# Transformer block: stick-breaking and chunked attention, gated convolution, SiLU feed-forward

A Trainium2 kernel in Tile, and a series of changes to it. Each change is traced through the code, then its result is given.

The kernel normalises token rows, transposes them into fp16 high and low halves, and projects them in three-matmul products on TensorE; ScalarE and VectorE evacuate PSUM, and queries, keys and values go out to DRAM tiles. `weave` interleaves two streams of work: `fill`, which traces projections and whose yielded costs advance `clock[0]`, and the attention pieces in `line`, which count down a wait beat by beat and move one generator step when it runs out. Work put off with `later` is traced when the clock reaches its time, and `done` holds a head back until its projections are stored. PSUM is split into the rings `acc`, `sc`, `tp` and `av`, and during `weave` `bank` makes sure that an old tile's readers are traced before a new tile takes its place. After `weave`, the feed-forward halves run with `stream.paced` set to False, and tracked dependencies and slot releases order everything.

## The inputs

The reference program's inputs, by name, type and shape:

~~~text
x: float32 [1, 2048, 1024]
attn_norm_w: float32 [1, 1024]
w_in: float32 [1, 1024, 3072]
q_norm_w: float32 [1, 64]
k_norm_w: float32 [1, 64]
rel_bias: float32 [1, 8, 257]
conv_w: float32 [1, 3, 256]
out_norm_w: float32 [1, 1024]
w_out: float32 [1, 1024, 1024]
ffn_norm_w: float32 [1, 1024]
w_gate: float32 [1, 1024, 2816]
w_up: float32 [1, 1024, 2816]
w_down: float32 [1, 2816, 1024]
~~~

## The kernel

This version passes the check below. Parts that the changes do not touch are left out, as marked.

~~~python
from contextlib import ExitStack
from itertools import chain, islice
import concourse.bass as bass
import concourse.tile as tile
from concourse import mybir
from concourse._compat import with_exitstack
from concourse.masks import make_identity
F32 = mybir.dt.float32
F32R = mybir.dt.float32r
F16 = mybir.dt.float16
BF16 = mybir.dt.bfloat16
I32 = mybir.dt.int32
AF = mybir.ActivationFunctionType
ALU = mybir.AluOpType
AX = mybir.AxisListType
D = 1024
KT = D // 128
HD = 64
EPS = 1e-6
NEG = -1e30
NEVER = -1e37
WSC = float(2 ** 14)
DOWN = float(2 ** -15)
GRP = 512
CW = 640
def run_all(steps):
    for _ in steps:
        pass
def f32(ap):
    return ap.bitcast(F32)
@with_exitstack
def trunk(ctx: ExitStack, tc: tile.TileContext, x, anw, w_in, qnw, knw, biasx, conv_w, onw, w_out,
          fnw, w_gate, w_up, w_down, out):
    nc = tc.nc
    NTOK = x.shape[0]
    NB = NTOK // 128
    NG = NTOK // GRP
    DFF = w_gate.shape[1]
    NF = DFF // 128
    HALVES = [list(range(NG - 1, NG // 2 - 1, -1)), list(range(NG // 2 - 1, -1, -1))]
    HT = NTOK // 2
    MUL = nc.vector
    SH_T = ("k c", dict(k=KT))
    SH_N = ("k c", dict(k=4))
    SH_QK = ("k s c", dict(k=4, s=2))
    consts = ctx.enter_context(tc.tile_pool(name="consts", bufs=1))
    hp = ctx.enter_context(tc.tile_pool(name="hp", bufs=1))
    wp = ctx.enter_context(tc.tile_pool(name="wp", bufs=8))
    xp = ctx.enter_context(tc.tile_pool(name="xp", bufs=6))
    sp = ctx.enter_context(tc.tile_pool(name="sp", bufs=4))
    dp = ctx.enter_context(tc.tile_pool(name="dp", bufs=1, space=bass.MemoryType.DRAM))
    ps = ctx.enter_context(tc.tile_pool(name="ps", bufs=1, space=bass.MemoryType.PSUM))
    ident = consts.tile([128, 128], F32, name="ident")
    make_identity(nc, ident)
    ones = consts.tile([128, 128], BF16, name="ones")
    nc.vector.memset(ones, 1.0)
    identb = consts.tile([128, 128], BF16, name="identb")
    make_identity(nc, identb)
    never = consts.tile([128, 128], BF16, name="never")
# ... lines 60 to 62 left out
    zero = consts.tile([128, 1], F32, name="zero")
    nc.vector.memset(zero, 0.0)
    nw = consts.tile([128, 2], F32, name="nw")
    cw = consts.tile([128, 2, 3], F32, name="cw")
    qks = consts.tile([128, 3], F32, name="qks")
    halo = consts.tile([128, 2, 2], F32, name="halo")
    nc.vector.memset(halo, 0.0)
    ydr = [dp.tile([128, D], F32, name=f"ydr{t}") for t in range(NB)]
    x1d = [dp.tile([128, D], F32, name=f"x1d{t}") for t in range(NB)]
    ynd = [dp.tile([128, D], F32, name=f"ynd{t}") for t in range(NB)]
    class Bank:
        rings = {}
        def __init__(self):
            self.done = False
            self.piece = running[0]
            self.force = None
        def read(self, what):
            def once():
                if not self.done:
                    self.done = True
                    what()
            self.force = once
            return once
    running = [None]
    def bank(name, bufs, cols=512):
        ring = Bank.rings.setdefault(name, [])
        if len(ring) == bufs:
            old = ring.pop(0)
            while not old.done:
                old.force() if old.force is not None else advance(old.piece)
        ring.append(Bank())
        return ps.tile([128, cols], F32, name=name, tag=name, bufs=bufs), ring[-1]
    def acc():
        return bank("acc", 2)
    def sc1():
        return bank("sc", 3)
    def tpb():
        return bank("tp", 2)
    def advance(p):
        before, running[0] = running[0], p
        wait = next(p[1], "over")
        running[0] = before
        if wait == "over":
            line.remove(p)
            traced[p[2]] -= 1
        else:
            p[0] = wait or 1
    line = []
    traced = [None, None]
    def small(n, name, dt=F32):
        return sp.tile([128, n], dt, name=name, tag=f"{name}{n}", bufs=4)
# ... lines 114 to 135 left out
    C_QA, C_KA, C_VA = 0, 256, 512
    C_QB, C_KB, C_VB = 768, 768 + 512, 768 + 1024
    C_GB = 768 + 1536
    def block(key):
        def cols(w, k, c, n):
            return [(lambda v: v, w[:, k, c:c + n])]
# ... lines 142 to 161 left out
    DS = {}
    INV = {}
    def descale(key, i):
        ds, one = DS[key]
        return ds[:, 0:1] if one else ds[:, i:i + 1]
    class Weights:
        def __init__(self, plan):
            self.plan = plan
            self.raw, self.ready, self.steps = {}, {}, {}
            self.at = 0
            self.paced = True
        def load(self, n):
            if n >= len(self.plan) or n in self.raw or n in self.ready or self.plan[n] in wd:
                return
            shape, one, gain, srcs = block(self.plan[n])
            tiles = []
            for unit in srcs:
                raw = wp.tile([128, D], F32, name="wr", tag="wr", bufs=4)
                rv = raw.rearrange(f"p ({shape[0]}) -> p {shape[0]}", **shape[1])
                for put, src in unit:
                    nc.sync.dma_start(put(rv), src)
                tiles.append(raw)
            self.raw[n] = tiles
        def split(self, n):
            if n >= len(self.plan) or n in self.ready:
                return
            key = self.plan[n]
            if key in wd and n not in self.raw:
                made = []
                for t in wd[key]:
                    w = wp.tile([128, 2, D], F16, name="w16", tag="w16")
                    nc.sync.dma_start(w, t)
                    made.append(w)
                self.ready[n] = made
                return
            self.load(n)
            shape, one, gain, srcs = block(key)
            tiles = self.raw.pop(n)
            self.ready[n] = made = []
            m = len(tiles)
            c = 1 if one else m
            ss = small(2, "ws", BF16)
            for i, raw in enumerate(tiles):
                with nc.allow_low_precision(reason="a bound, to a factor of two"):
                    nc.scalar.activation(junk(), raw, AF.Square, accum_out=ss[:, i:i + 1])
            yield 3.0
            o, bk = tpb()
            if one:
                for i in range(m):
                    nc.tensor.matmul(o[:, 0:1], ones, ss[:, i:i + 1], start=i == 0, stop=i == m - 1)
            else:
                nc.tensor.matmul(o[:, 0:m], ones, ss[:, 0:m], start=True, stop=True)
            t = small(2, "wt")
            sc = small(2, "wsc")
            nc.vector.tensor_scalar(t[:, :c].bitcast(I32), o[:, :c].bitcast(I32), 24, None,
                                    op0=ALU.logical_shift_right)
            nc.vector.tensor_scalar(sc[:, :c].bitcast(I32), t[:, :c].bitcast(I32), -1.0, 204.0,
                                    op0=ALU.mult, op1=ALU.add)
            nc.vector.tensor_scalar(sc[:, :c].bitcast(I32), sc[:, :c].bitcast(I32), 23, None,
                                    op0=ALU.logical_shift_left)
            ds = consts.tile([128, 2], F32, name=f"ds{len(DS)}")
            nc.vector.reciprocal(ds[:, :c], sc[:, :c])
            nc.vector.tensor_scalar(ds[:, :c], ds[:, :c], INV[gain], None, op0=ALU.mult)
            bk.done = True
            DS[key] = ds, one
            wd[key] = [dp.tile([128, 2, D], F16, name=f"wd{len(wd)}_{i}") for i in range(m)]
            for i, raw in enumerate(tiles):
                yield 1.5
                w = wp.tile([128, 2, D], F16, name="w16", tag="w16")
                nc.scalar.activation(raw, raw, AF.Copy, scale=sc[:, 0:1] if one else sc[:, i:i + 1])
                nc.scalar.copy(w[:, 0, :], raw)
                nc.gpsimd.tensor_tensor(w[:, 1, :], raw, w[:, 0, :], ALU.subtract)
                nc.sync.dma_start(wd[key][i], w)
                made.append(w)
        def start(self, n, after=0.0):
            self.steps[n] = self.split(n)
            if self.paced:
                later(after, lambda: self.more(n))
            else:
                run_all(self.steps[n])
        def more(self, n):
            after = next(self.steps[n], None)
            if after is not None:
                later(after, lambda: self.more(n))
        def get(self, key):
            n = self.at
            assert self.plan[n] == key, (key, self.plan[n])
            self.at += 1
            if n not in self.steps:
                self.steps[n] = self.split(n)
            run_all(self.steps[n])
            self.load(n + 1)
            self.start(n + 1, 2.0)
            self.load(n + 2)
            shape = SH_T if block(key)[0] is SH_T else SH_N
            v = f"p ({shape[0]}) -> p {shape[0]}"
            return [tuple(w[:, j, :].rearrange(v, **shape[1]) for j in range(2)) for w in self.ready.pop(n)]
    def load_down(f, low):
        raw = wp.tile([128, D], F32, name="wr", tag="wr", bufs=4)
        nc.sync.dma_start(raw, w_down[f * 128:(f + 1) * 128, :])
        hi = wp.tile([128, D], F32R, name="wh", tag="w16")
        nc.scalar.copy(hi, raw)
        lo = wp.tile([128, D], F32R, name="wl", tag="w16")
        low.tensor_tensor(lo, raw, f32(hi), ALU.subtract)
        return hi, lo
    def hcols(g):
        return hp.tile([128, KT, GRP], F16, name=f"hh{g % len(HALVES[0])}"), \
            hp.tile([128, KT, GRP], F16, name=f"hl{g % len(HALVES[0])}")
# ... lines 270 to 277 left out
            def parts(pk=p.rearrange("p (k c) -> p k c", k=4), ks=ks):
                nc.scalar.copy(hh[:, ks, cs], pk)
                nc.vector.tensor_tensor(hl[:, ks, cs], pk, hh[:, ks, cs], ALU.subtract)
# ... lines 281 to 283 left out
    GS = {}
    def gain_row(key):
        w = {"a": anw, "o": onw, "f": fnw}[key]
        gt = xp.tile([128, D], F32, name="gain", tag="gain", bufs=1)
        nc.sync.dma_start(gt, bass.AP(tensor=w.tensor, offset=w.offset, ap=[[0, 128], [1, D]]))
        if key not in GS:
            gs = consts.tile([128, 2], F32, name=f"gs{key}")
# ... lines 291 to 302 left out
    def junk():
        return xp.tile([128, D], BF16, name="junk", tag="junk", bufs=1)
    def rms_rows(tiles, gain):
        a = small(2, "sa")
        for i, xt in enumerate(tiles):
            nc.scalar.activation(junk(), xt, AF.Square, accum_out=a[:, i:i + 1])
        yield 0.0
        nc.vector.tensor_scalar(a, a, -0.5 / D, -0.5 * EPS, op0=ALU.mult, op1=ALU.add)
        r = rsqrt(a, 2, "rr")
        for i, xt in enumerate(tiles):
            nc.vector.scalar_tensor_tensor(xt, xt, r[:, i:i + 1], gain, op0=ALU.mult, op1=ALU.mult)
        yield 0.0
    def mm3(o, sh, sl, mh, ml, n, cost=0.65):
        for k in range(n):
            nc.tensor.matmul(o, sh(k), mh(k), start=(k == 0), stop=False)
            nc.tensor.matmul(o, sh(k), ml(k), start=False, stop=False)
            nc.tensor.matmul(o, sl(k), mh(k), start=False, stop=(k == n - 1))
            yield cost
    VS = {}
    ZS = {}
    kd, qd = [{(p, i, j): dp.tile([128, HT], F16, name=f"{n}d{p}_{i}{j}")
               for p in range(6) for i in range(2) for j in range(2)} for n in "kq"]
    vd = {(h, i): dp.tile([128, HT // 128, 4, 2, HD], F16, name=f"vd{h}_{i}")
          for h in range(0, 12, 4) for i in range(2)}
    def where(g):
        return (0, (g - NG // 2) * GRP) if g >= NG // 2 else (1, g * GRP)
    def late_consts():
# ... lines 330 to 333 left out
        row = consts.tile([128, 128], F32, name="nwr")
# ... lines 335 to 352 left out
    class Rows:
        def __init__(self, H, groups, fetch, norm=None):
            self.H, self.fetch, self.norm = H, fetch, norm
            self.todo = [(g, t) for g in groups for t in (0, 2)]
            self.made = set()
            self.got = {}
            self.patient = False
        def get(self, g, t):
            if (g, t) not in self.got:
                self.got[g, t] = [self.fetch(g, b) for b in (t, t + 1)]
            return self.got[g, t]
        def ahead(self):
            if self.todo:
                g, t = self.todo.pop(0)
                if t == 0:
                    self.H[g] = hcols(g)
                tiles = self.get(g, t)
                if t == 0:
                    self.get(g, 2)
                if self.norm is not None:
                    yield from self.norm(tiles)
                for b, xt in zip((t, t + 1), tiles):
                    yield from to_T(xt, *self.H[g], b)
                del self.got[g, t]
                self.made.add((g, t))
        def need(self, g, t):
            while (g, t) not in self.made:
                yield from self.ahead()
        def beside(self, steps):
            more = iter(()) if self.patient else self.ahead()
            self.patient = False
            for i, c in enumerate(steps):
                yield c
                if i % 4 == 3:
                    yield from islice(more, 1)
            yield from more
    def normed(key):
        gain = []
        def norm(tiles):
            if not gain:
                gain.append(gain_row(key))
            yield from rms_rows(tiles, gain[0])
        return norm
    def x_rows(H, groups):
        def fetch(g, b):
            xt = xp.tile([128, D], F32, name="xt", tag="xt")
            r0 = g * GRP + b * 128
            nc.sync.dma_start(xt, x[r0:r0 + 128, :])
            return xt
        return Rows(H, groups, fetch, normed("a"))
    def y_rows(H, groups):
        def fetch(g, b):
            yt = xp.tile([128, D], F32, name="yt", tag="xt")
            nc.sync.dma_start(yt, ynd[g * 4 + b])
            return yt
        return Rows(H, groups, fetch)
    def behind(what):
        if stream.paced:
            later(0.8, what)
        else:
            what()
    def proj_T(H, groups, u, use, between=None):
        wh, wl = u
        for g in groups:
            hh, hl = H[g]
            if between is not None and g == groups[-1]:
                yield from between()
            o, bk = acc()
            yield from mm3(o, lambda k: wh[:, k, :], lambda k: wl[:, k, :], lambda k: hh[:, k, :],
                           lambda k: hl[:, k, :], KT)
            behind(bk.read(lambda g=g, o=o: use(g, o)))
    def proj_N(H, groups, units, use, prep=None):
        for g in groups:
            hh, hl = H.get(g, (None, None))
            for t in range(0, 4, 2):
                if prep is not None:
                    yield from prep.need(g, t)
                    hh, hl = H[g]
                o, bk = acc()
                steps = chain.from_iterable(
                    mm3(o[:, s * 256:(s + 1) * 256], lambda k, cs=cs: hh[:, k, cs],
                        lambda k, cs=cs: hl[:, k, cs], lambda k: units[k // 4][0][:, k % 4],
                        lambda k: units[k // 4][1][:, k % 4], KT, 0.33)
                    for s, cs in ((s, slice((t + s) * 128, (t + s + 1) * 128)) for s in range(2)))
                yield from prep.beside(steps) if prep is not None else steps
                behind(bk.read(lambda g=g, t=t, o=o: use(g, t, o)))
    def put_parts(src, pair, g, d, scale):
        half, c = where(g)
        st = ap.tile([128, 2, 520], F16, name="st", tag="w2")[:, :, :GRP]
        nc.scalar.activation(st[:, 0, :], src, AF.Copy, scale=scale)
        nc.vector.scalar_tensor_tensor(st[:, 1, :], src, scale, st[:, 0, :], op0=ALU.mult, op1=ALU.subtract)
        for part in range(2):
            nc.sync.dma_start(d[pair, half, part][:, c:c + GRP], st[:, part, :])
    def v_block(H, groups, W, c0, head0, prep=None):
        units = W.get(("v", c0))
        if head0 not in VS:
            vs = consts.tile([128, 1], F32, name=f"vs{head0}")
            nc.vector.tensor_scalar(vs, descale(("v", c0), 0), 1.0 / (DOWN * WSC), None, op0=ALU.mult)
            for h in range(4):
                VS[head0 + h] = vs
        def use(g, t, o):
            st = ap.tile([128, 2, 4, 2, HD], F16, name="vst", tag="vst")
            ov = o.rearrange("p (n d) -> p n d", d=HD)
            sv = st.rearrange("p b h a d -> p (b h) a d")
            nc.scalar.activation(sv[:, :, 0, :], ov, AF.Copy, scale=DOWN)
            nc.vector.scalar_tensor_tensor(sv[:, :, 1, :], ov, DOWN, sv[:, :, 0, :],
                                           op0=ALU.mult, op1=ALU.subtract)
            hf, c = where(g)
            b = c // 128 + t
            nc.sync.dma_start(vd[head0, hf][:, b:b + 2], st)
        yield from proj_N(H, groups, units, use, prep)
    def stick_qk(H, groups, W, pair):
        key = ("qk", pair)
        u = W.get(key)
        if pair not in ZS:
            zs = consts.tile([128, 2], F32, name=f"zs{pair}")
            nc.vector.tensor_tensor(zs[:, 0:1], descale(key, 0), descale(key, 1), ALU.mult)
            nc.vector.tensor_scalar(zs[:, 0:1], zs[:, 0:1], HD ** -0.5 / DOWN ** 2, 1e-30, op0=ALU.mult,
                                    op1=ALU.max)
            nc.vector.tensor_scalar(zs[:, 1:2], zs[:, 0:1], -1.0, None, op0=ALU.mult)
            ZS[pair] = zs
        for i, d in enumerate((kd, qd)):
            yield from proj_T(H, groups, u[i], lambda g, o, i=i, d=d: put_parts(o, pair, g, d, DOWN))
    def chunk_qk(H, groups, W, pair):
        units = W.get(("cqk", pair))
        qk = {}
        qa = []
        def use(g, t, o):
            s = ap.tile([128, 512], F32, name="qk", tag="w2")
            nc.scalar.activation(s, o, AF.Copy, scale=descale(("cqk", pair), 0))
            sq = ap.tile([128, 520], F32, name="qs", tag="w2")
            nc.gpsimd.tensor_tensor(sq[:, :512], s, s, ALU.mult)
            if t == 0:
                qa.append(small(16, "qa"))
            a = qa[-1]
            nc.vector.reduce_sum(a[:, 4 * t:4 * t + 8], sq[:, :512].rearrange("p (n d) -> p n d", d=HD),
                                 axis=AX.X)
            qk[t] = s
            if t == 2:
                nc.vector.tensor_scalar(a, a, -0.5 / HD, -0.5 * EPS, op0=ALU.mult, op1=ALU.add)
                r = rsqrt(a, 16, "qr")
                for b in (0, 2):
                    sv = qk[b].rearrange("p (n d) -> p n d", d=HD)
                    rb = r[:, 4 * b:4 * b + 8, None]
                    nc.gpsimd.tensor_tensor(sv, sv, rb.to_broadcast([128, 8, HD]), ALU.mult)
                for w in range(2):
                    later(9.0 + 4.0 * w, lambda w=w, both=dict(qk): finish(g, w, both))
        def finish(g, w, both):
            tp, bk = tpb()
            for b in range(4):
                src = both[b // 2 * 2][:, (b % 2) * 256 + w * 128:(b % 2) * 256 + w * 128 + 128]
                nc.tensor.transpose(tp[:, b * 128:(b + 1) * 128], src, ident)
            put_parts(tp, 2 + pair, g, (qd, kd)[w], nw[:, w:w + 1])
            bk.done = True
        yield from proj_N(H, groups, units, use)
    def conv_block(H, groups, W, b, between=None):
        HC = {}
        GB = {}
        def use_gc(g, o):
            gc = ap.tile([128, 520], F32, name="gc", tag="w2")
            nc.scalar.activation(gc[:, :512], o, AF.Copy, scale=descale(("cx", b), 0))
            HC[g] = gc
        def use_xc(g, o):
# ... lines 516 to 520 left out
            t1 = ap.tile([128, 520], F32, name="t1", tag="w2")
            nc.vector.tensor_scalar(t1[:, :512], hc[:, 0:512], cw[:, b, 2:3], None, op0=ALU.mult)
            nc.vector.scalar_tensor_tensor(t1[:, :512], hc[:, 1:513], cw[:, b, 1:2], t1[:, :512],
                                           op0=ALU.mult, op1=ALU.add)
            nc.vector.scalar_tensor_tensor(t1[:, :512], hc[:, 2:514], cw[:, b, 0:1], t1[:, :512],
                                           op0=ALU.mult, op1=ALU.add)
            GB[g] = t1
        def use_gb(g, o):
            t1 = GB[g]
            nc.vector.scalar_tensor_tensor(t1[:, :512], o, descale(("cb", b), 0), t1[:, :512],
                                           op0=ALU.mult, op1=ALU.mult)
            later(3.0, lambda: finish(g, t1))
        def finish(g, t1):
            tp, bk = tpb()
            for i in range(4):
                nc.tensor.transpose(tp[:, i * 128:(i + 1) * 128], t1[:, i * 128:(i + 1) * 128], ident)
            yc = ap.tile([128, 520], F32, name="yc", tag="w2")
            nc.scalar.copy(yc[:, :512], tp)
            bk.done = True
            for i in range(4):
                nc.sync.dma_start(ydr[g * 4 + i][:, 768 + 128 * b:896 + 128 * b], yc[:, i * 128:(i + 1) * 128])
        u = W.get(("cx", b))
        yield from proj_T(H, groups, u[0], use_gc)
        yield from proj_T(H, groups, u[1], use_xc)
        yield from proj_T(H, groups, W.get(("cb", b))[0], use_gb, between)
    def turned(src, n):
        wh = ap.tile([128, CW], F16, name="wth", tag="wth")
        wl = ap.tile([128, CW], F16, name="wtl", tag="wtl")
        parts = [(0, 3), (3, 5)] if n == 5 else [(0, n)]
        tps = []
        for b0, b1 in parts:
            tps.append(tpb())
            for b in range(b0, b1):
                nc.tensor.transpose(tps[-1][0][:, (b - b0) * 128:(b - b0 + 1) * 128],
                                    src[:, b * 128:(b + 1) * 128], ident)
        yield
        for (tp, bk), (b0, b1) in zip(tps, parts):
            nc.scalar.activation(wh[:, b0 * 128:b1 * 128], tp[:, :(b1 - b0) * 128], AF.Copy, scale=WSC)
        yield
        for (tp, bk), (b0, b1) in zip(tps, parts):
            bk.done = True
            s = slice(b0 * 128, b1 * 128)
            nc.vector.scalar_tensor_tensor(wl[:, s], tp[:, :(b1 - b0) * 128], WSC, wh[:, s], op0=ALU.mult,
                                           op1=ALU.subtract)
        return wh, wl
    def weighted(av, wh, wl, vs, first, last):
        n = len(vs)
        def high(i):
            nc.tensor.matmul(av, wh[:, i * 128:(i + 1) * 128], vs[i], start=first and i == 0,
                             stop=last and i == n - 1 > 0)
        high(0)
        for i, v in enumerate(vs):
            nc.tensor.matmul(av[:, :HD], wl[:, i * 128:(i + 1) * 128], v[:, 0, :], start=False,
                             stop=last and n == 1)
        for i in range(1, n):
            high(i)
    def put_y(T, head, av, f):
        av, bk = av
        yield
        bk.done = True
        u = ap.tile([128, 2 * HD], F32, name="yu", tag="yu")
        nc.scalar.activation(u, av, AF.Copy, scale=f)
        yield
        nc.gpsimd.tensor_tensor(u[:, :HD], u[:, :HD], u[:, HD:], ALU.add)
        nc.sync.dma_start(ydr[T][:, head * HD:(head + 1) * HD], u[:, :HD])
    def scores(Q, cols, K, k0, n, diagonal=False):
        q1, q2 = Q
        z, bk = sc1()
        kc = K[:, k0:k0 + n]
        nc.tensor.matmul(z[:, :n], q1[:, cols], kc, start=True, stop=False)
        if diagonal:
            nc.tensor.matmul(z[:, :128], identb, never, start=False, stop=False)
        nc.tensor.matmul(z[:, :n], q2[:, cols], kc, start=False, stop=True)
        return z[:, :n], bk
    def open_av():
        return bank("av", 1, 2 * HD)
    def stick_tile(T, head, K, k0, Q, V, cols):
        state = {}
        def piece(b, n):
            N = n * 128
            def steps():
                z, bk = scores(Q, cols, K, (b - k0) * 128, N, b == T)
                yield
                bk.done = True
                be = ap.tile([128, CW], F32, name="be", tag="be")
                if b == T:
                    state["re"] = ap.tile([128, NB * 128 + 8], F32, name="re", tag="re")
                    nc.gpsimd.memset(state["re"][:, 0:1], 1.0)
                e = state["re"][:, (b - T) * 128:(b - T) * 128 + N + 1]
                re = e[:, 1:N + 1]
                nc.scalar.activation(re, z, AF.Sigmoid, scale=ZS[head // 2][:, 1:2])
                nc.scalar.activation(be[:, :N], z, AF.Sigmoid, scale=ZS[head // 2][:, 0:1])
                yield
                nc.vector.tensor_tensor_scan(re, re, zero.to_broadcast([128, N]),
                                             1.0 if b == T else e[:, 0:1], ALU.mult, ALU.add)
                MUL.tensor_tensor(be[:, 0:N], be[:, 0:N], e[:, 0:N], ALU.mult)
                yield 5
                w = yield from turned(be, n)
                yield 5
                if b == T:
                    state["av"] = open_av()
                av = state["av"]
                weighted(av[0], *w, [V[:, b + i - k0] for i in range(n)], b == T, b + n == NB)
                if b + n == NB:
                    yield from put_y(T, head, av, VS[head])
            return steps(), n
        b = T
        while b < NB:
            n = min(4, NB - b)
            yield piece(b, n)
            b += n
    def chunk_tile(T, head, K, k0, Q, V, cols, bias):
        n = min(5, NB - T)
        c0 = (T - k0) * 128
        def steps():
            s = ap.tile([128, CW], F32, name="s", tag="be")
            parts = [(0, 320), (320, 320)] if n == 5 else [(0, n * 128)]
            m = small(2, "m")
            zs = [scores(Q, cols, K, c0 + a, w) for a, w in parts]
            yield
            for i, ((z, bk), (a, w)) in enumerate(zip(zs, parts)):
                bk.done = True
                nc.vector.tensor_tensor_reduce(s[:, a:a + w], z, bias[:, a:a + w], 1.0, NEG, ALU.add,
                                               ALU.max, m[:, i:i + 1])
            nm = small(1, "nm")
            other = m[:, 1:2] if len(parts) == 2 else m[:, 0:1]
            nc.vector.tensor_scalar(nm, m[:, 0:1], other, qks[:, 2:3], op0=ALU.max, op1=ALU.mult)
            yield
            tot = small(1, "tot")
            nc.scalar.activation(s[:, :n * 128], s[:, :n * 128], AF.Exp, bias=nm, scale=qks[:, 1:2],
                                 accum_out=tot)
            yield 2
            f = small(1, "f")
            nc.vector.reciprocal(f, tot)
            nc.vector.tensor_tensor(f, f, VS[head], ALU.mult)
            yield 3
            w = yield from turned(s, n)
            yield 5
            av = open_av()
            weighted(av[0], *w, [V[:, T + b - k0] for b in range(n)], True, True)
            yield from put_y(T, head, av, f)
        yield steps(), n
    def attend(half, groups, head):
        k0 = min(groups) * 4
        stick = head < 4
        more = 0 if half == 0 else (HT if stick else 512)
        K = ap.tile([128, HT + more], F16, name="k", tag="k")
        V = ap.tile([128, (HT + more) // 128, 2, HD], F16, name="v", tag="v")
        rows = slice(head % 2 * 64, head % 2 * 64 + 64)
        for j in range(2):
            at = slice(j * 64, j * 64 + 64)
            nc.sync.dma_start(K[at, :HT], kd[head // 2, half, j][rows, :])
            if more:
                nc.sync.dma_start(K[at, HT:], kd[head // 2, 0, j][rows, :more])
        nc.sync.dma_start(V[:, :HT // 128], vd[head // 4 * 4, half][:, :, head % 4])
        if more:
            nc.sync.dma_start(V[:, HT // 128:], vd[head // 4 * 4, 0][:, :more // 128, head % 4])
        if not stick:
            bias = ap.tile([128, CW], F32, name="bias", tag="bias")
            nc.sync.dma_start(bias, biasx[head - 4])
            nc.gpsimd.tensor_scalar(bias, bias, qks[:, 0:1], None, op0=ALU.mult)
            nc.gpsimd.memset(bias[0:64, 576:640], NEG)
            nc.gpsimd.memset(bias[64:128, 0:64], NEG)
        for g in groups:
            c = where(g)[1]
            q1 = ap.tile([128, GRP], F16, name="q1", tag="q")
            q2 = ap.tile([128, GRP], F16, name="q2", tag="q")
            for j in range(2):
                src = qd[head // 2, half, j][rows, c:c + GRP]
                for i, q in enumerate((q1, q2)):
                    at = (i + j) % 2 * 64
                    nc.sync.dma_start(q[at:at + 64, :], src)
            for t in range(3, -1, -1):
                T = g * 4 + t
                cols = slice(t * 128, (t + 1) * 128)
                if stick:
                    yield from stick_tile(T, head, K, k0, (q1, q2), V, cols)
                else:
                    yield from chunk_tile(T, head, K, k0, (q1, q2), V, cols, bias)
    def y_fetch(T):
        yt = xp.tile([128, D], F32, name="yt", tag="xt")
        nc.sync.dma_start(yt, ydr[T])
        return yt
    def y_norm(T, yt, gain, tmp):
        a = small(16, "ya")
        for i in range(2):
            sq = tmp()[:, :512]
            nc.scalar.activation(sq, yt[:, i * 512:(i + 1) * 512], AF.Square)
            nc.vector.reduce_sum(a[:, 8 * i:8 * i + 8], sq.rearrange("p (n d) -> p n d", d=HD), axis=AX.X)
        nc.vector.tensor_scalar(a, a, -0.5 / HD, -0.5 * EPS, op0=ALU.mult, op1=ALU.add)
        r = rsqrt(a, 16, "yr")
        yv = yt.rearrange("p (n d) -> p n d", d=HD)
        nc.vector.tensor_tensor(yv, yv, r[:, :, None].to_broadcast([128, 16, HD]), ALU.mult)
        nc.gpsimd.tensor_tensor(yt, yt, gain, ALU.mult)
        nc.sync.dma_start(ynd[T], yt)
    def y_norms(half):
        assert traced[half] == 0, (half, traced)
        groups = HALVES[half]
        gain = gain_row("o")
        for i, g in enumerate(groups):
            for t in range(4):
                def start(T=g * 4 + t):
                    yt = y_fetch(T)
                    later(5.0, lambda: y_norm(T, yt, gain, lambda: ap.tile([128, 520], F32, name="ysq", tag="w2")))
                later(6.0 * (4 * i + t), start)
    def out_proj(H, groups, W, prep, rows):
        for g in groups:
            for cb in range(4):
                cc = slice(cb * 256, (cb + 1) * 256)
                units = W.get(("o", cb))
                def use(g, t, o, cb=cb, cc=cc):
                    xs = xp.tile([128, 2, 256], F32, name="xs", tag="xs", bufs=2)
                    T = g * 4 + t
                    nc.sync.dma_start(xs, x[T * 128:T * 128 + 256, cc].rearrange("(b p) c -> p b c", p=128))
                    nc.vector.scalar_tensor_tensor(xs, o.rearrange("p (b c) -> p b c", b=2),
                                                   descale(("o", cb), 0), xs, op0=ALU.mult, op1=ALU.add)
                    for b in range(2):
                        nc.sync.dma_start(x1d[T + b][:, cc], xs[:, b, :])
                yield from proj_N(H, [g], units, use, prep if cb == 0 else None)
                if g == groups[-1] and cb in (1, 2) and len(groups) > 1:
                    yield from rows.ahead()
    def ffn_rows(H, groups):
        def fetch(g, b):
            xt = xp.tile([128, D], F32, name="xf", tag="xt")
            last_row[where(g)[0]] = nc.sync.dma_start(xt, x1d[g * 4 + b])
            return xt
        return Rows(H, groups, fetch, normed("f"))
    HF = [{}, {}]
# ... lines 749 to 752 left out
    done = set()
    def later(after, what):
        waiting.append((clock[0] + after, what))
        waiting.sort(key=lambda w: w[0])
    def fill():
        H = [{}, {}, {}]
        W = stream
        rows = [x_rows(H[0], HALVES[0]), x_rows(H[1], HALVES[1]), y_rows(H[2], HALVES[0])]
        for half, groups in enumerate(HALVES):
# ... lines 762 to 767 left out
            yield from stick_qk(H[half], groups, W, 0)
            later(8.0, lambda half=half: done.add((half, 0)))
            yield from stick_qk(H[half], groups, W, 1)
            later(8.0, lambda half=half: done.add((half, 1)))
            yield from conv_block(H[half], groups, W, 0)
            for p in range(4):
# ... lines 774 to 781 left out
    HALF = [("v", C_VA), ("qk", 0), ("qk", 1), ("cx", 0), ("cb", 0), ("v", C_VB), ("cqk", 0), ("cqk", 1),
            ("v", C_VB + 256), ("cqk", 2), ("cqk", 3), ("cx", 1), ("cb", 1)]
    OUT = [("o", cb) for cb in range(4)]
    FFN = [("gu", f) for f in range(NF)]
    stream = Weights(HALF * 2 + OUT * len(HALVES[0]) + FFN + OUT * len(HALVES[1]) + FFN)
    def hidden(u, h):
        (wh, wl), (hh, hl) = u, h
        o, bk = acc()
        bk.done = True
        yield from mm3(o, lambda k: wh[:, k, :], lambda k: wl[:, k, :], lambda k: hh[:, k, :],
                       lambda k: hl[:, k, :], KT)
        return o
    def weave():
        ng = len(HALVES[0])
        unit = 5.2 * ng
        start = 3.6 * ng + 4 * unit
        whole = 3.6 * ng + 24 * unit
        src = fill()
        def run(upto):
            while clock[0] < upto:
                c = next(src, None)
                if c is None:
                    while waiting:
                        waiting.pop(0)[1]()
                    return False
                clock[0] += c
                while waiting and waiting[0][0] <= clock[0]:
                    waiting.pop(0)[1]()
            return True
        def count(half):
            bl = [NB - 4 * g - t for g in HALVES[half] for t in range(4)]
            return (4 * sum((b + 3) // 4 for b in bl) + 8 * len(bl),
                    4 * sum(bl) + 8 * sum(min(5, b) for b in bl))
        ends = [whole + start + 8.0, 2 * whole + 11.6 * unit / 1.4]
        BLK = 0.5
        def beat(gap):
            for p in list(line):
                p[0] -= 1
                if p[0] == 0:
                    advance(p)
            run(clock[0] + gap / 3)
        def stage(p, half, gap):
            beat(gap)
            beat(gap)
            line.append([1, p, half])
            beat(gap)
        for half, groups in enumerate(HALVES):
            pieces, blocks = count(half)
            traced[half] = pieces
            origin = None
            spent = 0.0
            at = 0
            for head in range(12):
                need = (half, head // 2 if head < 4 else 2 + (head - 4) // 2)
                while need not in done:
                    run(clock[0] + 0.5)
                for p in attend(half, groups, head):
                    if origin is None:
                        origin = clock[0]
                        step = (ends[half] - origin + BLK * blocks) / pieces
                    at += 1
                    spent += BLK * p[1]
                    stage(p[0], half, max(0.0, origin + at * step - spent - clock[0]))
        while line:
            beat(1.0)
        run(1e9)
        stream.paced = False
    with tc.tile_pool(name="ap", bufs=1) as ap0:
        class _Pool:
            BUFS = dict(k=2, q=4, be=5, re=2, w2=8, wth=3, wtl=3, v=2, vst=1, yu=2, bias=2)
            def tile(self, shape, dt, name, tag):
                return ap0.tile(shape, dt, name=name, tag=tag, bufs=self.BUFS[tag])
        ap = _Pool()
        with tc.manual_schedule(engines={mybir.EngineType.PE, mybir.EngineType.DVE, mybir.EngineType.Activation}):
            weave()
    fp = ctx.enter_context(tc.tile_pool(name="fp", bufs=1))
    def ffn(half, groups):
        X1 = {}
        H = HF[half]
        def product(u, g):
            steps = hidden(u, H[g])
            while True:
                try:
                    next(steps)
                except StopIteration as e:
                    return e.value
        def silu(f, o):
            sg = fp.tile([128, GRP], F32, name="sg", tag="sg", bufs=3)
            nc.scalar.activation(sg, o, AF.Silu, scale=descale(("gu", f), 0))
            return sg
        def gated(f, sg, o):
            nc.vector.scalar_tensor_tensor(sg, o, descale(("gu", f), 1), sg, op0=ALU.mult, op1=ALU.mult)
            gh = fp.tile([128, GRP], F32R, name="gh", tag="gh", bufs=8)
            gl = fp.tile([128, GRP], F32R, name="gl", tag="gl", bufs=8)
            nc.scalar.copy(gh, sg)
            nc.vector.tensor_tensor(gl, sg, f32(gh), ALU.subtract)
            return gh, gl
        def down(fs, G, W):
            for g in groups:
                for t in range(4):
                    cs = slice(t * 128, (t + 1) * 128)
                    for c in range(2):
                        cc = slice(c * 512, (c + 1) * 512)
                        o, bk = sc1()
                        bk.done = True
# ... lines 887 to 899 left out
        for fs in sets:
            G = {f: {} for f in fs}
            if half == 0 and prev is not None and blocks:
                T = blocks.pop(0)
                if not ygain:
                    ygain.append(gain_row("o"))
                y_norm(T, y_fetch(T), ygain[0], lambda: fp.tile([128, GRP], F32, name="ysq", tag="sg", bufs=3))
            if prev is None:
# ... lines 908 to 915 left out
                with tc.issue_after(last_row[half].ins):
                    for g in groups:
                        for t in range(4):
                            x1 = fp.tile([128, D], F32, name="x1", tag="x1", bufs=8)
# ... lines 920 to 929 left out
        for g in groups:
            for t in range(4):
                T = g * 4 + t
# ... lines 933 to 935 left out
    H = {}
    run_all(out_proj(H, groups, stream, y_rows(H, groups), frows[1]))
    ffn(1, groups)
def kernel(**inputs):
# ... lines 940 to 944 left out
    args = [nc.dram_tensor(n, a.shape, mybir.dt.from_np(a.dtype), kind="ExternalInput").ap()
            for n, a in arrays.items()]
    shape = arrays["in_x"].shape
    args.append(nc.dram_tensor("out_0", shape, F32, kind="ExternalOutput").ap())
# ... lines 949 to 952 left out
def layout(inputs):
    import numpy as np
    a = {}
    a["in_x"] = np.ascontiguousarray(np.asarray(inputs["x"])[0, ::-1])
    rel = np.clip(np.arange(CW)[None, :] - np.arange(128)[:, None], -128, 128) + 128
    for n in ("attn_norm_w", "w_in", "q_norm_w", "k_norm_w", "rel_bias", "conv_w", "out_norm_w", "w_out",
              "ffn_norm_w", "w_gate", "w_up", "w_down"):
        v = np.asarray(inputs[n])[0]
        if n == "rel_bias":
            v = v[:, rel]
        a["in_" + n] = np.ascontiguousarray(v)
    return a
~~~

## The check

Each version is built for the chip and then run in the instruction-level simulator with its race detector on. The run must end, and the outputs must be finite and agree with the reference within bounds. A version can fail by a data race (a PSUM bank conflict among them), a semaphore race, a deadlock, NaN or inf, wrong values, a read of memory that it has not written, or a refusal by the build. The simulator fills memory that was never written with NaN and refuses most reads of bytes that still belong to an earlier tile. Tile gives a tile its slot at its first write; tiles of one tag take their slots in the order in which the code first writes them, while other ready work may be reordered; a deadlock over slots is found when the kernel is built.

## Change 1, to the kernel above

~~~diff
--- before.py
+++ after.py
@@ -406,6 +406,11 @@
             nc.sync.dma_start(yt, ynd[g * 4 + b])
             return yt
         return Rows(H, groups, fetch)
+    def store(after, dst, src):
+        if stream.paced:
+            later(after, lambda: nc.sync.dma_start(dst, src))
+        else:
+            nc.sync.dma_start(dst, src)
     def behind(what):
         if stream.paced:
             later(0.8, what)
@@ -421,7 +426,7 @@
             yield from mm3(o, lambda k: wh[:, k, :], lambda k: wl[:, k, :], lambda k: hh[:, k, :],
                            lambda k: hl[:, k, :], KT)
             behind(bk.read(lambda g=g, o=o: use(g, o)))
-    def proj_N(H, groups, units, use, prep=None):
+    def proj_N(H, groups, units, use, prep=None, pre=None):
         for g in groups:
             hh, hl = H.get(g, (None, None))
             for t in range(0, 4, 2):
@@ -852,7 +857,7 @@
             def tile(self, shape, dt, name, tag):
                 return ap0.tile(shape, dt, name=name, tag=tag, bufs=self.BUFS[tag])
         ap = _Pool()
-        with tc.manual_schedule(engines={mybir.EngineType.PE, mybir.EngineType.DVE, mybir.EngineType.Activation}):
+        with tc.manual_schedule(engines={mybir.EngineType.PE}):
             weave()
     fp = ctx.enter_context(tc.tile_pool(name="fp", bufs=1))
     def ffn(half, groups):
~~~

The change adds an uncalled `store` helper and an unused `pre` parameter to `proj_N`, and drops DVE and Activation from the engines in `tc.manual_schedule`, leaving PE. Two things are to be checked: whether PE's fixed order can always advance when DVE and Activation work is reordered around the shared slots, and whether the in-place chain through `state["re"]` in `stick_tile` stays ordered by tracked dependencies.

The PSUM rings are `acc` 2, `sc` 3, `tp` 2 and `av` 1, which fill the eight banks that the Trainium skill's PSUM page gives. When a ring is full, `bank` pops the oldest entry and loops `while not old.done`, so its Activation and DVE readers are traced before the new tile's first matmul. In SBUF, a piece writes `wth` on its ninth beat and `weighted` reads it on the fifteenth; pieces enter `line` three beats apart, so three slots suffice. Slots of one tag go out in code order, and freeing two queues removes ordering edges and adds none. PE therefore waits only for work traced earlier.

In `stick_tile` Activation writes `re`, `tensor_tensor_scan` rewrites it in place, and `MUL.tensor_tensor` reads `e[:, 0:N]`: two tracked read-after-write edges. The next piece's `e[:, 0:1]` is the last column that this scan wrote, a third such edge. A piece traces its scan on its third beat, before `stage` appends the next piece, so each reader is traced after its writer.

Verdict: it passes the check.

Result: the version passed the check.

## Change 2, to the kernel above

~~~diff
--- before.py
+++ after.py
@@ -728,7 +728,7 @@
             for cb in range(4):
                 cc = slice(cb * 256, (cb + 1) * 256)
                 units = W.get(("o", cb))
-                def use(g, t, o, cb=cb, cc=cc):
+                def use(g, t, o):
                     xs = xp.tile([128, 2, 256], F32, name="xs", tag="xs", bufs=2)
                     T = g * 4 + t
                     nc.sync.dma_start(xs, x[T * 128:T * 128 + 256, cc].rearrange("(b p) c -> p b c", p=128))
~~~

The change removes the default arguments `cb=cb, cc=cc` from `use` in `out_proj`, so both names are read from the enclosing loop when `use` runs. Two things are to be checked: whether every `use` that `behind` defers runs before the loop rebinds `cc`, and whether `descale(("o", cb), 0)` in `use` belongs to the weights that produced `o`.

`fill` builds `y_rows(H[2], HALVES[0])`, and `paced` turns False only at the end of `weave`, so the first half's `use` calls go through `later(0.8, what)`. The lambda in `proj_N` freezes `g`, `t` and `o`; `use` looks up `cc` and `cb` when it runs. The `t == 0` call runs by the third step of the `t == 2` product. After the `t == 2` product of `cb` 0, `behind` is the last statement, and the loop sets `cc` to columns 256 to 512 with no yield between. The call runs three 0.33 steps later and stores there.

In the last group no later `cb` 0 follows, and the call of `cb` 3 keeps columns 768 to 1024. Columns 0 to 256 of the two `x1d` row blocks at `t == 2` are thus never stored, a quarter of each tile. `ffn_rows` loads whole `x1d` rows and meets the NaN fill.

`descale(("o", cb), 0)` likewise takes the next block's scale for this `o`. That fault gives finite wrong numbers, which only the output comparison could show, so the unwritten columns are met first.

Verdict: it produces NaN or inf.

Result: the version produced NaN or inf.

~~~text
NonfiniteError: x1d10_125 has 32768 nan elements, 25%
~~~

## Change 3, on top of change 1

This one passes the check and is taken as given; later changes start from it.

~~~diff
--- before.py
+++ after.py
@@ -231,7 +231,7 @@
                 nc.scalar.activation(raw, raw, AF.Copy, scale=sc[:, 0:1] if one else sc[:, i:i + 1])
                 nc.scalar.copy(w[:, 0, :], raw)
                 nc.gpsimd.tensor_tensor(w[:, 1, :], raw, w[:, 0, :], ALU.subtract)
-                nc.sync.dma_start(wd[key][i], w)
+                store(5.0, wd[key][i], w)
                 made.append(w)
         def start(self, n, after=0.0):
             self.steps[n] = self.split(n)
@@ -434,6 +434,8 @@
                     yield from prep.need(g, t)
                     hh, hl = H[g]
                 o, bk = acc()
+                if pre is not None:
+                    pre(g, t)
                 steps = chain.from_iterable(
                     mm3(o[:, s * 256:(s + 1) * 256], lambda k, cs=cs: hh[:, k, cs],
                         lambda k, cs=cs: hl[:, k, cs], lambda k: units[k // 4][0][:, k % 4],
@@ -447,7 +449,7 @@
         nc.scalar.activation(st[:, 0, :], src, AF.Copy, scale=scale)
         nc.vector.scalar_tensor_tensor(st[:, 1, :], src, scale, st[:, 0, :], op0=ALU.mult, op1=ALU.subtract)
         for part in range(2):
-            nc.sync.dma_start(d[pair, half, part][:, c:c + GRP], st[:, part, :])
+            store(2.0, d[pair, half, part][:, c:c + GRP], st[:, part, :])
     def v_block(H, groups, W, c0, head0, prep=None):
         units = W.get(("v", c0))
         if head0 not in VS:
@@ -464,7 +466,7 @@
                                            op0=ALU.mult, op1=ALU.subtract)
             hf, c = where(g)
             b = c // 128 + t
-            nc.sync.dma_start(vd[head0, hf][:, b:b + 2], st)
+            store(2.0, vd[head0, hf][:, b:b + 2], st)
         yield from proj_N(H, groups, units, use, prep)
     def stick_qk(H, groups, W, pair):
         key = ("qk", pair)
@@ -543,7 +545,7 @@
             nc.scalar.copy(yc[:, :512], tp)
             bk.done = True
             for i in range(4):
-                nc.sync.dma_start(ydr[g * 4 + i][:, 768 + 128 * b:896 + 128 * b], yc[:, i * 128:(i + 1) * 128])
+                store(1.5, ydr[g * 4 + i][:, 768 + 128 * b:896 + 128 * b], yc[:, i * 128:(i + 1) * 128])
         u = W.get(("cx", b))
         yield from proj_T(H, groups, u[0], use_gc)
         yield from proj_T(H, groups, u[1], use_xc)
@@ -570,24 +572,19 @@
         return wh, wl
     def weighted(av, wh, wl, vs, first, last):
         n = len(vs)
-        def high(i):
-            nc.tensor.matmul(av, wh[:, i * 128:(i + 1) * 128], vs[i], start=first and i == 0,
-                             stop=last and i == n - 1 > 0)
-        high(0)
         for i, v in enumerate(vs):
-            nc.tensor.matmul(av[:, :HD], wl[:, i * 128:(i + 1) * 128], v[:, 0, :], start=False,
-                             stop=last and n == 1)
-        for i in range(1, n):
-            high(i)
+            c = slice(i * 128, (i + 1) * 128)
+            nc.tensor.matmul(av, wh[:, c], v[:, 0, :], start=first and i == 0, stop=False)
+            nc.tensor.matmul(av, wl[:, c], v[:, 0, :], start=False, stop=False)
+            nc.tensor.matmul(av, wh[:, c], v[:, 1, :], start=False, stop=last and i == n - 1)
     def put_y(T, head, av, f):
         av, bk = av
         yield
         bk.done = True
-        u = ap.tile([128, 2 * HD], F32, name="yu", tag="yu")
+        u = ap.tile([128, HD], F32, name="yu", tag="yu")
         nc.scalar.activation(u, av, AF.Copy, scale=f)
-        yield
-        nc.gpsimd.tensor_tensor(u[:, :HD], u[:, :HD], u[:, HD:], ALU.add)
-        nc.sync.dma_start(ydr[T][:, head * HD:(head + 1) * HD], u[:, :HD])
+        yield 2
+        nc.sync.dma_start(ydr[T][:, head * HD:(head + 1) * HD], u)
     def scores(Q, cols, K, k0, n, diagonal=False):
         q1, q2 = Q
         z, bk = sc1()
@@ -598,7 +595,7 @@
         nc.tensor.matmul(z[:, :n], q2[:, cols], kc, start=False, stop=True)
         return z[:, :n], bk
     def open_av():
-        return bank("av", 1, 2 * HD)
+        return bank("av", 1, HD)
     def stick_tile(T, head, K, k0, Q, V, cols):
         state = {}
         def piece(b, n):
@@ -655,7 +652,7 @@
             nc.scalar.activation(s[:, :n * 128], s[:, :n * 128], AF.Exp, bias=nm, scale=qks[:, 1:2],
                                  accum_out=tot)
             yield 2
-            f = small(1, "f")
+            f = sp.tile([128, 1], F32, name="f", tag="f", bufs=8)
             nc.vector.reciprocal(f, tot)
             nc.vector.tensor_tensor(f, f, VS[head], ALU.mult)
             yield 3
@@ -717,7 +714,7 @@
         yv = yt.rearrange("p (n d) -> p n d", d=HD)
         nc.vector.tensor_tensor(yv, yv, r[:, :, None].to_broadcast([128, 16, HD]), ALU.mult)
         nc.gpsimd.tensor_tensor(yt, yt, gain, ALU.mult)
-        nc.sync.dma_start(ynd[T], yt)
+        store(4.0, ynd[T], yt)
     def y_norms(half):
         assert traced[half] == 0, (half, traced)
         groups = HALVES[half]
@@ -853,11 +850,11 @@
         stream.paced = False
     with tc.tile_pool(name="ap", bufs=1) as ap0:
         class _Pool:
-            BUFS = dict(k=2, q=4, be=5, re=2, w2=8, wth=3, wtl=3, v=2, vst=1, yu=2, bias=2)
+            BUFS = dict(k=2, q=4, be=5, re=2, w2=8, wth=3, wtl=3, v=2, vst=1, yu=4, bias=2)
             def tile(self, shape, dt, name, tag):
                 return ap0.tile(shape, dt, name=name, tag=tag, bufs=self.BUFS[tag])
         ap = _Pool()
-        with tc.manual_schedule(engines={mybir.EngineType.PE}):
+        with tc.manual_schedule(engines={mybir.EngineType.PE, mybir.EngineType.SP}):
             weave()
     fp = ctx.enter_context(tc.tile_pool(name="fp", bufs=1))
     def ffn(half, groups):
~~~

## Change 4, on top of change 3

~~~diff
--- before.py
+++ after.py
@@ -231,7 +231,7 @@
                 nc.scalar.activation(raw, raw, AF.Copy, scale=sc[:, 0:1] if one else sc[:, i:i + 1])
                 nc.scalar.copy(w[:, 0, :], raw)
                 nc.gpsimd.tensor_tensor(w[:, 1, :], raw, w[:, 0, :], ALU.subtract)
-                store(5.0, wd[key][i], w)
+                nc.sync.dma_start(wd[key][i], w)
                 made.append(w)
         def start(self, n, after=0.0):
             self.steps[n] = self.split(n)
@@ -434,8 +434,6 @@
                     yield from prep.need(g, t)
                     hh, hl = H[g]
                 o, bk = acc()
-                if pre is not None:
-                    pre(g, t)
                 steps = chain.from_iterable(
                     mm3(o[:, s * 256:(s + 1) * 256], lambda k, cs=cs: hh[:, k, cs],
                         lambda k, cs=cs: hl[:, k, cs], lambda k: units[k // 4][0][:, k % 4],
@@ -449,7 +447,7 @@
         nc.scalar.activation(st[:, 0, :], src, AF.Copy, scale=scale)
         nc.vector.scalar_tensor_tensor(st[:, 1, :], src, scale, st[:, 0, :], op0=ALU.mult, op1=ALU.subtract)
         for part in range(2):
-            store(2.0, d[pair, half, part][:, c:c + GRP], st[:, part, :])
+            nc.sync.dma_start(d[pair, half, part][:, c:c + GRP], st[:, part, :])
     def v_block(H, groups, W, c0, head0, prep=None):
         units = W.get(("v", c0))
         if head0 not in VS:
@@ -850,11 +848,11 @@
         stream.paced = False
     with tc.tile_pool(name="ap", bufs=1) as ap0:
         class _Pool:
-            BUFS = dict(k=2, q=4, be=5, re=2, w2=8, wth=3, wtl=3, v=2, vst=1, yu=4, bias=2)
+            BUFS = dict(k=2, q=4, be=5, re=2, w2=8, wth=3, wtl=3, v=2, vst=1, yu=2, bias=2)
             def tile(self, shape, dt, name, tag):
                 return ap0.tile(shape, dt, name=name, tag=tag, bufs=self.BUFS[tag])
         ap = _Pool()
-        with tc.manual_schedule(engines={mybir.EngineType.PE, mybir.EngineType.SP}):
+        with tc.manual_schedule(engines={mybir.EngineType.PE, mybir.EngineType.DVE, mybir.EngineType.Activation}):
             weave()
     fp = ctx.enter_context(tc.tile_pool(name="fp", bufs=1))
     def ffn(half, groups):
~~~

The change makes the `wd` and `put_parts` stores immediate again, drops the `pre` call, sets `yu=2`, and replaces SP with DVE and Activation in the manual engines. Two things are to be checked: whether the deferred store of the single `vst` tile is traced before Activation's next `vst` write, and whether two `yu` slots cover every `put_y` between its activation and its store.

In `v_block`, `use` fills the only `vst` slot: Activation writes `sv[:, :, 0, :]`, DVE writes `sv[:, :, 1, :]`, and `store(2.0, vd[head0, hf][:, b:b + 2], st)` is put off. `behind` delays `use` by 0.8, so it runs by the third 0.33 step of the next `v_block` product. At least thirteen of that product's sixteen steps remain, 4.29 units, before the next `use` is even queued. The store falls due after 2.0 and is traced first. For its data the DMA waits only for those two writers, and SP is free of trace order, so Activation's next `vst` write gets the slot.

`put_y` writes `u` on a piece's sixteenth beat and, after `yield 2`, stores it on the eighteenth; stick and chunk pieces take the same beats to get there. Pieces start three beats apart. When `tpb` is called from `fill`, `bank` can pull a piece through `turned` by at most two beats, which lets two `u` tiles overlap. The tile of the piece before those two was already stored, so two slots cover every `put_y`.

Verdict: it passes the check.

Result: the version passed the check.

## Change 5, on top of change 3

~~~diff
--- before.py
+++ after.py
@@ -466,7 +466,7 @@
                                            op0=ALU.mult, op1=ALU.subtract)
             hf, c = where(g)
             b = c // 128 + t
-            store(2.0, vd[head0, hf][:, b:b + 2], st)
+            nc.sync.dma_start(vd[head0, hf][:, b:b + 2], st)
         yield from proj_N(H, groups, units, use, prep)
     def stick_qk(H, groups, W, pair):
         key = ("qk", pair)
@@ -545,7 +545,7 @@
             nc.scalar.copy(yc[:, :512], tp)
             bk.done = True
             for i in range(4):
-                store(1.5, ydr[g * 4 + i][:, 768 + 128 * b:896 + 128 * b], yc[:, i * 128:(i + 1) * 128])
+                nc.sync.dma_start(ydr[g * 4 + i][:, 768 + 128 * b:896 + 128 * b], yc[:, i * 128:(i + 1) * 128])
         u = W.get(("cx", b))
         yield from proj_T(H, groups, u[0], use_gc)
         yield from proj_T(H, groups, u[1], use_xc)
@@ -652,7 +652,7 @@
             nc.scalar.activation(s[:, :n * 128], s[:, :n * 128], AF.Exp, bias=nm, scale=qks[:, 1:2],
                                  accum_out=tot)
             yield 2
-            f = sp.tile([128, 1], F32, name="f", tag="f", bufs=8)
+            f = small(1, "f")
             nc.vector.reciprocal(f, tot)
             nc.vector.tensor_tensor(f, f, VS[head], ALU.mult)
             yield 3
@@ -714,7 +714,7 @@
         yv = yt.rearrange("p (n d) -> p n d", d=HD)
         nc.vector.tensor_tensor(yv, yv, r[:, :, None].to_broadcast([128, 16, HD]), ALU.mult)
         nc.gpsimd.tensor_tensor(yt, yt, gain, ALU.mult)
-        store(4.0, ynd[T], yt)
+        nc.sync.dma_start(ynd[T], yt)
     def y_norms(half):
         assert traced[half] == 0, (half, traced)
         groups = HALVES[half]
@@ -730,15 +730,19 @@
             for cb in range(4):
                 cc = slice(cb * 256, (cb + 1) * 256)
                 units = W.get(("o", cb))
-                def use(g, t, o, cb=cb, cc=cc):
-                    xs = xp.tile([128, 2, 256], F32, name="xs", tag="xs", bufs=2)
+                XS = {}
+                def pre(g, t, cc=cc, XS=XS):
                     T = g * 4 + t
-                    nc.sync.dma_start(xs, x[T * 128:T * 128 + 256, cc].rearrange("(b p) c -> p b c", p=128))
+                    XS[t] = xp.tile([128, 2, 256], F32, name="xs", tag="xs", bufs=3)
+                    nc.sync.dma_start(XS[t], x[T * 128:T * 128 + 256, cc].rearrange("(b p) c -> p b c", p=128))
+                def use(g, t, o, cb=cb, cc=cc, XS=XS):
+                    xs = XS[t]
+                    T = g * 4 + t
                     nc.vector.scalar_tensor_tensor(xs, o.rearrange("p (b c) -> p b c", b=2),
                                                    descale(("o", cb), 0), xs, op0=ALU.mult, op1=ALU.add)
                     for b in range(2):
-                        nc.sync.dma_start(x1d[T + b][:, cc], xs[:, b, :])
-                yield from proj_N(H, [g], units, use, prep if cb == 0 else None)
+                        store(1.5, x1d[T + b][:, cc], xs[:, b, :])
+                yield from proj_N(H, [g], units, use, prep if cb == 0 else None, pre)
                 if g == groups[-1] and cb in (1, 2) and len(groups) > 1:
                     yield from rows.ahead()
     def ffn_rows(H, groups):
@@ -850,11 +854,11 @@
         stream.paced = False
     with tc.tile_pool(name="ap", bufs=1) as ap0:
         class _Pool:
-            BUFS = dict(k=2, q=4, be=5, re=2, w2=8, wth=3, wtl=3, v=2, vst=1, yu=4, bias=2)
+            BUFS = dict(k=2, q=4, be=5, re=2, w2=8, wth=3, wtl=3, v=2, vst=1, yu=2, bias=2)
             def tile(self, shape, dt, name, tag):
                 return ap0.tile(shape, dt, name=name, tag=tag, bufs=self.BUFS[tag])
         ap = _Pool()
-        with tc.manual_schedule(engines={mybir.EngineType.PE, mybir.EngineType.SP}):
+        with tc.manual_schedule(engines={mybir.EngineType.PE, mybir.EngineType.DVE, mybir.EngineType.Activation}):
             weave()
     fp = ctx.enter_context(tc.tile_pool(name="fp", bufs=1))
     def ffn(half, groups):
~~~

The change prefetches `xs` in `pre`, defers `x1d` stores, makes the `vd`, `ydr` and `ynd` stores immediate, shrinks `yu` and `f`, and makes DVE and Activation manual instead of SP. Two things are to be checked: whether deferred stores from `w16`, `w2` and `xs` are traced before those slots are rewritten, and whether two `yu` slots cover each `put_y` until its store.

`ss` is two wide, so a key has at most two `w16` tiles and eight slots hold four keys. `get` has queued a key's stores, due 5.0 later, before its products start; the fourth key after it is split only after the products of this key and the next two, at least 5.2 units each. `put_parts` stores fall due 2.0 after its `w2` tile is written, while `use` calls come about five units apart and `w2` has eight slots. An `xs` tile's stores are traced by the eighth step of the following product, and three slots allow two more loads. Each store waits for its own tile's writers, all traced before it, and SP is free to issue it.

`put_y` writes `u` on a piece's sixteenth beat and stores it on the eighteenth. Pieces start three beats apart and `bank` can pull one forward by two, so at most two `u` tiles overlap and two slots hold them. `f` is written on the fifth beat and last read on the sixteenth; the fourth piece after it writes on the seventeenth, so four slots suffice.

Verdict: it passes the check.

Result: the version passed the check.
